# A change to a kernel

A Trainium2 kernel in raw Bass. Each change is traced through the code before it is run; then its result is given, and at the end why.

## The inputs

From the reference program:

~~~python
D_MODEL = 2048
BATCH = 1
SEQ = 256
DEPTH = 1
N_MIXERS = 3
EPS = 1e-6
GLA_HEADS = 4
GLA_DK = D_MODEL // 2
GLA_DV = D_MODEL
GLA_HK = GLA_DK // GLA_HEADS
GLA_HV = GLA_DV // GLA_HEADS
GLA_RANK = 16
GLA_TAU = 16.0
GLA_CHUNK = 64
GLA_IN = 2 * GLA_DK + 2 * GLA_DV + GLA_RANK
POOL_WINDOWS = (2, 4, 8, 16)
POOL_GROUPS = 4
POOL_GW = D_MODEL // POOL_GROUPS
DIFF_HEADS = 8
DIFF_HD = D_MODEL // DIFF_HEADS // 2
DIFF_VD = 2 * DIFF_HD
Q_BLOCK = 128
REL_BUCKETS = 32
REL_MAX_DIST = 128
FFN_HIDDEN = ((8 * D_MODEL + 3 * 256 - 1) // (3 * 256)) * 256
N_GLA = (DEPTH + 2) // N_MIXERS
N_POOL = (DEPTH + 1) // N_MIXERS
N_DIFF = DEPTH // N_MIXERS
D_HEAD = 128
NSA_HEADS = 8
NSA_KV_GROUPS = 2
NSA_Q_PER_KV = NSA_HEADS // NSA_KV_GROUPS
SB_HEADS = 8
MIX_WIDTH = (NSA_HEADS + SB_HEADS) * D_HEAD
NSA_KV_WIDTH = NSA_KV_GROUPS * D_HEAD
IN_WIDTHS = (NSA_HEADS * D_HEAD,) + (NSA_KV_WIDTH,) * 6 + (NSA_HEADS * 3,) + (SB_HEADS * D_HEAD,) * 3
IN_COLS = sum(IN_WIDTHS)
def setup_inputs(seed=0):
    out = dict(first_inputs(seed))
    for name, value in second_inputs(seed + 1).items():
        if name != "x":
            out[name + "_2"] = value
    return out
def setup_inputs(seed=0):
    import zlib
    import numpy as np
    out = dict(_drawn_inputs(seed))
    spreads = {}
    factors = {'gla_b_a': 3.096,
     'gla_g_norm': 5.999,
     't5_table_2': 3.016,
     'norm_mix_2': 5.576,
     'cmp_pos_k_2': 8.0,
     'cmp_pos_v_2': 8.0,
     'norm_mem_q_2': 8.0,
     'norm_mem_kv_2': 8.0,
     'norm_ffn_2': 58.432,
     'norm_final_2': 7.708}
    for name, (base, spread) in spreads.items():
        noise = np.random.default_rng([zlib.crc32(name.encode()), seed]).standard_normal(out[name].shape)
        drawn = base * np.exp(spread * noise) if base else spread * noise
        out[name] = __import__('jax').numpy.asarray(drawn.astype(out[name].dtype))
    for name, factor in factors.items():
        out[name] = (out[name] * factor).astype(out[name].dtype)
    return out
~~~

## The kernel

This version passes the check below. Parts that the changes do not touch are left out, as marked.

~~~python
import math
from contextlib import ExitStack
import numpy as np
import concourse.bass as bass
from concourse import mybir
P = 128
D = 2048
KD = D // P
TOK = 256
TT = TOK // P
GLA_H, GLA_DK, GLA_DV, GLA_RANK = 4, D // 2, D, 16
FFN = ((8 * D + 3 * 256 - 1) // (3 * 256)) * 256
NSA_H, NSA_G, SB_H, DH = 8, 2, 8, 128
NSA_R = NSA_H // NSA_G
CMP_LEN, CMP_STRIDE = 32, 16
N_CMP = (TOK - CMP_LEN) // CMP_STRIDE + 1
BUCKETS, MAX_DIST = 32, 128
MEM_H, N_MEM = 4, 256
PEER_H, PEER_K, PEER_KEYS = 8, 16, 128
PEER_E = PEER_H * PEER_K
NEG = -1e30
EPS = 1e-6
ATT_SCALE = DH ** -0.5
GLA_SCALE = (GLA_DK // GLA_H) ** -0.5
LEVELS = [64, 32, 16, 8, 4, 2, 1]
SB_START, SB_END = 16512, 229368
CH = 512
TILE = 2048
RING = 4
UNIT = TILE // 2
UNITS = 4
ROWS = 8
CHOICES = [(0, 0, 2), (0, 2, 5), (0, 5, 8), (1, 0, 3), (1, 3, 6), (1, 6, 8)]
DOT_ROUNDS = [[(0, 1, 1), (1, 3, 2), (3, 5, 3), (5, 7, 4), (7, 8, None)], [(0, 1, 5), (1, 8, None)]]
FREE = ROWS + 1
T_GLA_IN = 0
T_GLA_OUT = T_GLA_IN + 48
T_GU = T_GLA_OUT + 16
N_GU = 2 * FFN // CH
T_DOWN = T_GU + 4 * N_GU
N_DOWN = FFN // P
T_IN2 = T_DOWN + N_DOWN
T_CMP = T_IN2 + 44
T_OUT2 = T_CMP + 4
T_MEM = T_OUT2 + 16
T_MEMO = T_MEM + 12
T_PQ = T_MEMO + 4
N_TILES = T_PQ + 16
C_ID, C_ONE = 0, 128
C_AFTER = 256
C_SB = C_AFTER + 128
C_CV = C_SB + 384
C_I16 = C_CV + 32
N_KEPT = C_I16 + 16
C_DIAG = N_KEPT
C_LVL = C_DIAG + 128
C_OH = C_LVL + 128 * len(LEVELS)
N_CONST = C_OH + 512
W_G0, W_G1, W_GMIX, W_GMQ, W_GMKV, W_GFFN = 0, 16, 32, 48, 64, 80
W_BA, W_GN = 96, 104
W_GATE = 112
W_POS = W_GATE + 384
W_W2 = W_POS + 64
W_TAB = W_W2 + 256
W_KEPT = W_TAB + 8
W_ALR = W_KEPT
W_A2 = W_ALR + 256
N_PAR = W_A2 + 1024
# ... lines 69 to 93 left out
def gelu(ch, V, ALU, dve, sem, x, tmp, poly, tanh):
    ch.link(V.tensor_tensor(tmp, x, x, ALU.mult))
    ch.link(V.tensor_scalar(tmp, tmp, 0.044715, 1.0, ALU.mult, ALU.add))
    ch.mark(V.tensor_tensor(tmp, tmp, x, ALU.mult), poly)
    dve.wait_ge(sem(tanh), 1)
# ... lines 99 to 112 left out
def hybrid_block(nc, stream, par, consts, xT, memT, subk, gfin_row, u_tab, v_tab, bias_scratch, bias_rows, out, upto=99):
    f32, u32 = mybir.dt.float32, mybir.dt.uint32
    ALU = mybir.AluOpType
    ACT = mybir.ActivationFunctionType
    X = mybir.AxisListType.X
    with ExitStack() as ctx:
        def sb(name, shape, dt=f32):
            return ctx.enter_context(nc.sbuf_tensor(name, shape, dt))
        sems = {}
        def sem(name):
            if name not in sems:
                sems[name] = ctx.enter_context(nc.semaphore(name))
            return sems[name]
        f32r = mybir.dt.float32r
        at = SB_START
        def place(name, shape, dt=f32, at=at):
            return nc.alloc_sbuf_tensor_at(name, shape, dt, offset=at), at + 4 * int(np.prod(shape[1:]))
        rows, _ = place("rows", [P, ROWS, D])
        ring, at = place("ring", [P, RING, TILE], at=at)
        WH, at = place("WH", [P, UNITS, UNIT], f32r, at)
        WL, at = place("WL", [P, UNITS, UNIT], f32r, at)
        XT, at = place("XT", [P, KD, TOK], at=at)
        XR, _ = place("XR", [P, TT, D], at=at)
        HH, at = place("HH", [P, KD, TOK], f32r, at)
# ... lines 137 to 140 left out
        ps = ctx.enter_context(nc.psum_tensor("ps", [P, 8, 512], f32))
        N_ARENA = (SB_END - at) // 4
        ARENA_AT = at
        arena, _ = place("arena", [P, N_ARENA], at=at)
        def split_views(name, at, tiles):
            h, b = place(name + "_h", [P, tiles, TOK], f32r, ARENA_AT + 4 * at)
            l, b = place(name + "_l", [P, tiles, TOK], f32r, b)
            return h, l, (b - ARENA_AT) // 4
        def take(at, *shape, parts=P):
            n = int(np.prod(shape))
            assert at + n <= N_ARENA, (at, n)
            v = arena[0:parts, at:at + n]
            names = "abcd"[:len(shape)]
            if len(shape) > 1:
                v = v.rearrange(f"p ({' '.join(names)}) -> p {' '.join(names)}",
                                **{k: s for k, s in zip(names[1:], shape[1:])})
            return v, at + n
        ident, ones = CO[:, C_ID:C_ID + P], CO[:, C_ONE:C_ONE + P]
# ... lines 159 to 163 left out
        RS = XT
        SC, a = take(a, GLA_H, 3, P)
        TMP, a = take(a, 8, P)
        AT, _ = take(a - 8 * P, TOK, parts=GLA_RANK)
        GC, a = take(a, N_CONST - N_KEPT)
        GP, a = take(a, N_PAR - W_KEPT)
        QP, KP = QPK[:, 0:8, :], QPK[:, 8:16, :]
# ... lines 171 to 177 left out
        KSW, a = take(a, 4, TOK)
        VSW, a = take(a, TT, 4, P)
        QS, a = take(a, SB_H, TOK)
        KS, a = take(a, SB_H, TOK)
        VS, a = take(a, TT, SB_H * P)
        BIAS0, a = take(a, NSA_H, P)
        BIAS1, a = take(a, NSA_H, TOK)
        BIAS = [BIAS0, BIAS1]
        BLK, _ = take(a, 2, CMP_LEN, 2 * N_CMP)
        SBZ, b = take(a, 2, 384)
        SBA, b = take(b, 2, 384)
        SBF, b = take(b, 2, 384)
        SBW, b = take(b, 2, 384)
        L, a = take(a, 2, 4, TOK)
        SQ2, _ = take(a, KD, TOK)
        PT, a = take(a, 2, 1536)
        PTC1, a = take(a, NSA_R, TOK, parts=N_CMP)
        PTC0, _ = take(NSA_H * TOK, NSA_R, TOK, parts=N_CMP)
        PTCS = [PTC0, PTC1]
        GT, a = take(a, TT, 24)
        SM, a = take(a, 512)
        VC, a = take(a, 2, P, parts=N_CMP)
        PC, a = take(a, TT, NSA_H, N_CMP)
        GE, a = take(a, 4, 4 * N_CMP)
        ML, a = take(0, KD, TOK)
        MNH, MNL, _ = split_views("MN", a, KD)
        ME, a = take(a, TT, MEM_H, N_MEM)
        MPT, a = take(a, 2, MEM_H, TOK)
        MOH, MOL, a = split_views("MO", a, MEM_H)
        a = 3 * KD * TOK
        SQ3, a = take(a, KD, TOK)
        MK, a = take(a, MEM_H, TOK)
        MV, a = take(a, TT, MEM_H * P)
        MQ, a = take(a, MEM_H, TOK)
# ... lines 212 to 217 left out
        SQ4, _ = take(a, KD, TOK)
# ... lines 219 to 231 left out
        XN = XR
        JUNK = S2.rearrange("p a b -> p (a b)")
        GROW = SS.rearrange("p a b -> p (a b)")
        FIN = HN
# ... lines 236 to 240 left out
        TI, BI, BH, IDU, STG = (v.bitcast(u32) for v in (TI, BI, BH, IDU, STG))
        full = [sem(f"weight_tile_in_slot{s}") for s in range(RING)]
        hi_done = sem("weight_units_leading_part")
        split = sem("weight_units_split")
        used = sem("weight_units_multiplied")
        pair_free = [sem(f"chunk_pair{s}_read") for s in range(2)]
        c_tanh = sem("gu_tanh_done")
        NORMS = {
# ... lines 249 to 252 left out
        ACT_SQUARES = {"norm0": [0, 1], "norm1": [0, 1, 2], "norm2": [2, 0, 1], "memn": [0, 1], "norm3": [0, 1, 2], "norm4": [0, 1, 2]}
        DVE_SQUARES = {"norm0": [2, 3], "norm1": [3], "norm2": [3], "memn": [2, 3], "norm3": [3], "norm4": [3]}
        def wait_norm(eng, step, name):
            eng.wait_ge(sem(step + "_ready"), NORMS[step].index(name) + 1)
        def wait_square(eng, name, g):
            for side, groups in (("act", ACT_SQUARES), ("dve", DVE_SQUARES)):
                if g in groups[name]:
                    before = sum(len(groups[m]) for m in NORMS["sums"][:NORMS["sums"].index(name)])
                    eng.wait_ge(sem(f"squares_{side}"), before + groups[name].index(g) + 1)
        def norm_group(name, g):
            return 4 * NORMS["sums"].index(name) + g + 1
        class Chain:
            def __init__(self, eng, name):
                self.eng, self.sem, self.n, self.off = eng, sem(name), 0, 0
            def post(self, ins):
                self.n += 1
                ins.then_inc(self.sem, 1)
            def join(self):
                self.eng.wait_ge(self.sem, self.off + self.n)
            def link(self, ins):
                self.post(ins)
                self.join()
            def mark(self, ins, name):
                self.link(ins)
                self.eng.sem_inc(sem(name), 1)
        def half_tile(t, at):
            return t[:, at % UNITS, :]
        def raw_half(u):
            return ring[:, u // 2 % RING, (u % 2) * UNIT:(u % 2 + 1) * UNIT]
        def split_hi(act, u, i=0):
            if u % 2 == 0:
                act.wait_ge(full[u // 2 % RING], 16 * (u // 2 // RING + 1) + i * 32)
            if u >= UNITS:
                act.wait_ge(used, i * 16 + (u - UNITS + 1))
                act.wait_ge(sem("params_in"), 32)
            nc.scalar.activation(half_tile(WH, u), raw_half(u), ACT.Copy).then_inc(hi_done, 1)
        def split_lo(dve, u, i=0):
            dve.wait_ge(hi_done, i * 16 + (u + 1))
            dve.wait_ge(sem("params_in"), 32)
            nc.vector.tensor_tensor(half_tile(WL, u), raw_half(u), half_tile(WH, u).bitcast(f32), ALU.subtract).then_inc(split, 1)
        class Splitter:
            def __init__(self, eng, step):
                self.eng, self.step, self.next = eng, step, 0
            def until(self, tiles):
                while self.next < min(2 * tiles + UNITS, 2 * n_all):
                    self.step(self.eng, self.next)
                    self.next += 1
# ... lines 300 to 306 left out
        def pair(c):
            return ps[:, 2 * (c % 2):2 * (c % 2) + 2, :]
        def pair_sub(c):
            return pair(c).rearrange("p b (s t) -> p (b s) t", t=TOK)
        block = ctx.enter_context(nc.Block())
        @block.sync
        def _(sp):
# ... lines 314 to 318 left out
            for s in range(RING):
                sp.dma_start(ring[:, s, :], stream[s]).then_inc(full[s], 16)
            with sp.Fori(1, n_all // RING) as i:
                for s in range(RING):
                    sp.wait_ge(split, i * (2 * RING) + 2 * (s + 1 - RING))
                    sp.dma_start(ring[:, s, :], stream[bass.ds(i * RING + s, 1)].rearrange("a p n -> (a p) n")).then_inc(full[s], 16)
            if upto < 8:
                sp.wait_ge(sem("end"), 1)
# ... lines 327 to 331 left out
        def _(pe):
            mm = nc.tensor.matmul
            def three(o, pairs, start, stop):
                for n, (l, r) in enumerate(pairs):
                    last = mm(o, l, r, start=start and n == 0, stop=stop and n == 2)
                return last
            def chunk(c, t, rhs, form, tiles=4, i=0, i_pair=0, ready=None):
                xh, xl = rhs
                pe.wait_ge(pair_free[c % 2], c // 2 + 1 + i_pair)
                for u in range(2 * t, 2 * (t + tiles)):
                    if ready and u % 2 == 0:
                        name, count = ready
                        pe.wait_ge(sem(name), count + (u // 2 - t))
                    pe.wait_ge(split, i * 16 + (u + 1))
                    wh, wl = (half_tile(w, u).rearrange("p (k n) -> p k n", k=2) for w in (WH, WL))
                    for k in range(2):
# ... lines 348 to 355 left out
                        else:
                            o = pair(c)
                            for s in range(TT):
                                h, l = xh[:, kt, s * P:(s + 1) * P], xl[:, kt, s * P:(s + 1) * P]
                                last = three(o[:, s, :], ((h, wh[:, k, :]), (h, wl[:, k, :]), (l, wh[:, k, :])),
                                             start=first, stop=end)
                    last.then_inc(used, 1)
            def chunks(c, t, count, rhs, form, ready):
                with pe.Fori(0, count // 2) as i:
                    for j in range(2):
                        chunk(c + j, t + 4 * j, rhs, form, i=i, i_pair=i, ready=ready)
            def square_sum(name, src, groups, bank=4):
                order = (ACT_SQUARES[name] + DVE_SQUARES[name])
                for g in groups:
                    wait_square(pe, name, g)
                    for k in range(4):
                        last = mm(ps[:, bank, 0:TOK], ones, src[:, 4 * g + k, :], start=g == order[0] and k == 0,
                                  stop=g == order[3] and k == 3)
                if groups[-1] == order[3]:
                    last.then_inc(sem("sums_ready"), 1)
            XX = (HH, HL)
# ... lines 377 to 451 left out
            def down(j, i=0, first=False, end=False):
                if j % 4 == 0:
                    pe.wait_ge(sem("ffn_act_split"), i * 2 + (j // 4 + 1))
                for u in range(2 * (T_DOWN + j), 2 * (T_DOWN + j) + 2):
                    pe.wait_ge(split, i * 16 + (u + 1))
                    for m in range(8):
                        s = 8 * (u % 2) + m
                        h, l = half_tile(WH, u)[:, m * P:(m + 1) * P], half_tile(WL, u)[:, m * P:(m + 1) * P]
                        xh, xl = HH[:, j % 8, :], HL[:, j % 8, :]
                        last = three(allo[:, s, :], ((h, xh), (h, xl), (l, xh)),
                                     start=first and s % 2 == 0, stop=end and s % 2 == 1)
                    last.then_inc(used, 1)
            for j in range(8):
                down(j, first=j == 0)
# ... lines 466 to 475 left out
            for tt in range(TT):
                for k in range(KD):
                    last = mm(ps[:, 4, 64 * tt:64 * tt + 24], SQ2[:, k, tt * P:(tt + 1) * P],
                              PA[:, W_GATE + 24 * k:W_GATE + 24 * k + 24], start=k == 0, stop=k == KD - 1)
            last.then_inc(sem("gate_logits"), 1)
            pe.wait_ge(sem("blocks_ready"), 1)
            for kv in range(2):
                for j in range(4):
                    u = 2 * T_CMP + 4 * kv + j
                    pe.wait_ge(split, u + 1)
                    for l in range(8):
                        for part in (WH, WL):
                            last = mm(ps[:, 5 + kv, 0:2 * N_CMP], half_tile(part, u)[:, l * P:(l + 1) * P].bitcast(f32),
                                      BLK[:, kv, 8 * j + l, :], start=j + l == 0 and part is WH, stop=j == 3 and l == 7 and part is WL)
                    last.then_inc(used, 1)
            pe.wait_ge(sem("cmp_gelu"), 1)
            mm(ps[:, 7, 0:2 * N_CMP], PA[:, W_W2:W_W2 + P], GE[:, 0, 0:2 * N_CMP], start=True, stop=True)
            for g in range(NSA_G):
                last = mm(ps[0:N_CMP, 7, P + g * P:P + (g + 1) * P], GE[:, 0, 30 + g * N_CMP:30 + (g + 1) * N_CMP],
                          PA[:, W_W2 + P:W_W2 + 2 * P], start=True, stop=True)
            last.then_inc(sem("cmp_out"), 1)
            if upto < 5:
                return
            pe.wait_ge(sem("cmp_out_read"), 1)
            pe.wait_ge(sem("gates_ready"), 1)
# ... lines 501 to 508 left out
            def nsa_logits(n):
                g, b, tt = n // 4, n // 2 % 2, n % 2
                keys = (tt + 1) * P
                if n >= 2:
                    pe.wait_ge(sem("nsa_logits_read"), n - 1)
                elif n == 1:
                    pe.wait_ge(sem("cmp_logits_read"), 2)
                for r in range(NSA_R):
                    o = ps[:, 2 + 2 * (n % 2) + r // 2, (r % 2) * TOK:(r % 2) * TOK + keys]
                    last = mm(o, QN[:, NSA_R * g + r, tt * P:(tt + 1) * P], KSW[:, 2 * b + g, 0:keys],
                              start=True, stop=True)
                last.then_inc(sem("nsa_logits"), 1)
            def nsa_transposes(n):
                tt = n % 2
                pe.wait_ge(sem("nsa_p"), n + 1)
                pe.wait_ge(sem("transposes_read"), n + 4)
                for st in range(tt + 1):
                    for r in range(NSA_R):
                        last = nc.tensor.transpose(ps[:, 6 + st, r * P:(r + 1) * P], L[:, n % 2, r, st * P:(st + 1) * P], ident)
                last.then_inc(sem("transposes"), 1)
            def cmp_transposes(g, tt):
                n = 2 * g + tt
                pe.wait_ge(sem("cmp_p"), tt + 1)
                if n >= 2:
                    pe.wait_ge(sem("transposes_read"), n - 1)
                for r in range(NSA_R):
                    last = nc.tensor.transpose(ps[0:N_CMP, 6 + n % 2, r * P:(r + 1) * P], PC[:, tt, NSA_R * g + r, :], ident)
                last.then_inc(sem("transposes"), 1)
# ... lines 537 to 541 left out
            for g in range(NSA_G):
# ... lines 543 to 550 left out
                for r in range(NSA_R):
                    o = ps[:, r // 2, (r % 2) * TOK:(r % 2 + 1) * TOK]
                    mm(o, VC[:, g, :], PTCS[g][:, r, :], start=True, stop=False)
                    for b in range(2):
                        mm(o, VSW[:, 0, 2 * b + g, :], PT[:, b, r * TOK:(r + 1) * TOK], start=False, stop=False)
                        last = mm(o[:, P:TOK], VSW[:, 1, 2 * b + g, :], PT[:, b, 1024 + r * P:1024 + (r + 1) * P],
                                  start=False, stop=b == 1)
                last.then_inc(sem("nsa_o"), 1)
            after_mask = CO[:, C_AFTER:C_AFTER + P]
            pe.wait_ge(sem("nsa_o_read"), 2)
            for n in range(SB_H // 2):
                if n == 0:
                    pe.wait_ge(sem("nsa_logits_read"), 8)
                for j in range(2):
                    h = 2 * n + j
                    o = ps[:, j, :]
                    mm(o[:, 0:TOK], KS[:, h, 0:P], QS[:, h, :], start=True, stop=True)
                    last = mm(o[:, TOK:TOK + P], KS[:, h, P:TOK], QS[:, h, P:TOK], start=True, stop=True)
                last.then_inc(sem("sb_z"), 1)
                pe.wait_ge(sem("sb_fail"), n + 1)
                for j in range(2):
                    o = ps[:, 2 + j, :]
                    mm(o[:, 0:TOK], after_mask, SBF[:, j, 0:TOK], start=True, stop=False)
                    mm(o[:, P:TOK], ones, SBF[:, j, TOK:TOK + P], start=False, stop=False)
                    last = mm(o[:, TOK:TOK + P], after_mask, SBF[:, j, TOK:TOK + P], start=False, stop=True)
                last.then_inc(sem("sb_after"), 1)
                pe.wait_ge(sem("sb_w"), n + 1)
                if n:
                    pe.wait_ge(sem("sb_o_read"), n)
                for j in range(2):
# ... lines 581 to 583 left out
                    last = mm(o[:, P:TOK], VS[:, 1, h * P:(h + 1) * P], SBW[:, j, TOK:TOK + P], start=False, stop=True)
                last.then_inc(sem("sb_o"), 1)
            pe.wait_ge(sem("sb_o_read"), 4)
            c = chunk_of["out2"]
# ... lines 588 to 632 left out
            def turn(src, n0):
                for m in range(8):
                    n = n0 + m
                    tt, k0 = m // 4, 4 * (m % 4)
                    if n >= 4:
                        pe.wait_ge(sem("turned_read"), n - 3)
                    for k in range(4):
                        last = nc.tensor.transpose(ps[:, n % 4, k * P:(k + 1) * P], src[:, k0 + k, tt * P:(tt + 1) * P], ident)
                    last.then_inc(sem("turned"), 1)
# ... lines 642 to 650 left out
        def _(pool):
# ... lines 652 to 655 left out
            pool.wait_ge(sem("bias_row_masked"), 1)
            pool.dma_start(bias_scratch, rstd[0:NSA_H, 2:4, :].rearrange("h a b -> h (a b)")).then_inc(sem("bias_stored"), 16)
            pool.wait_ge(sem("bias_stored"), 16)
            row = bass.AP(bias_scratch.tensor, 0, [[0, P], [512, NSA_H], [1, 512]])
# ... lines 660 to 686 left out
            pool.wait_ge(sem("nsa_o"), 2)
# ... lines 688 to 719 left out
        def _(act):
            ch = Chain(act, "act_chain")
            A = nc.scalar.activation
            W = Splitter(act, split_hi)
            def squares(name, src, dst, groups=None):
                for g in ACT_SQUARES[name] if groups is None else groups:
                    A(dst[:, 4 * g:4 * g + 4, :], src[:, 4 * g:4 * g + 4, :], ACT.Square).then_inc(sem("squares_act"), 1)
            def root(name, cols):
                wait_norm(act, "means", name)
                ch.mark(A(cols, cols, ACT.Sqrt), "roots_ready")
            def leading(name, src, dst):
                for g in range(4):
                    act.wait_ge(sem("norm_scaled"), 4 * norm_group(name, g))
                    A(dst[:, 4 * g:4 * g + 4, :], src[:, 4 * g:4 * g + 4, :], ACT.Copy).then_inc(sem("norm_leading"), 1)
# ... lines 734 to 753 left out
            def gla_chunk(n):
                c = 4 + n
                W.until(4 * c + 4)
                act.wait_ge(used, 8 * c + 8)
                if n < 4:
                    ch.link(A(VN[:, :, n * CH:(n + 1) * CH], pair(c), ACT.Copy))
                    act.sem_inc(pair_free[c % 2], 1)
                    act.sem_inc(sem("v_ready"), 1)
                else:
                    m = n - 4
                    ch.mark(A(RS[:, 4 * m:4 * m + 4, :], pair_sub(c), ACT.Tanh, scale=0.5), "r_tanh")
            def level_exp(n):
                act.wait_ge(sem("level_diff"), n)
                ch.mark(A(flat, flat, ACT.Exp), "level_exp")
# ... lines 768 to 780 left out
            for h in range(GLA_H):
                act.wait_ge(sem("gla_y"), h + 1)
                A(HH[:, 4 * h:4 * h + 4, :], QPK[:, 4 * h:4 * h + 4, :], ACT.Copy).then_inc(sem("gla_y_leading"), 1)
            act.dma_start(XT[:, :, :], xT).then_inc(sem("x_in"), 16)
            for n in range(4):
# ... lines 786 to 794 left out
            with act.Fori(0, N_GU // 2) as i:
                for j in range(2):
                    for u in range(2 * (T_GU + 4 * j) + UNITS, 2 * (T_GU + 4 * j + 4) + UNITS):
                        split_hi(act, u, i)
                    act.wait_ge(used, i * 16 + 2 * (T_GU + 4 * j + 4))
                    act.wait_ge(sem("gu_half"), i * 2 + (j + 1))
                    act.wait_ge(sem("params_in"), 32)
                    g = ps[:, 2 * ((c0 + j) % 2), :]
                    A(TH[:, j, :, :], g.rearrange("p (s t) -> p s t", t=TOK), ACT.Tanh, scale=0.5).then_inc(c_tanh, 1)
            act.wait_ge(c_tanh, N_GU)
            with act.Fori(0, N_DOWN // 8) as i:
# ... lines 806 to 820 left out
            for n, form in enumerate("TTTTNTTTTNN"):
                W.until(T_IN2 + 4 * n + 4)
                act.wait_ge(used, 2 * (T_IN2 + 4 * n + 4))
                ch.link(A(dst[n], pair_sub(c + n) if form == "T" else pair(c + n), ACT.Copy))
                act.sem_inc(pair_free[(c + n) % 2], 1)
                act.sem_inc(sem("in2_ready"), 1)
            act.wait_ge(sem("gate_logits"), 1)
            for tt in range(TT):
                ch.link(A(GT[:, tt, :], ps[:, 4, 64 * tt:64 * tt + 24], ACT.Tanh, scale=0.5))
            act.sem_inc(sem("gates_tanh"), 1)
            W.until(T_CMP + 4)
            act.wait_ge(sem("cmp_poly"), 1)
            ch.mark(A(GE[:, 2, :], GE[:, 2, :], ACT.Tanh, scale=math.sqrt(2 / math.pi)), "cmp_tanh")
            act.wait_ge(sem("cmp_out"), 1)
            ch.link(A(GE[:, 1, 0:2 * N_CMP], ps[:, 7, 0:2 * N_CMP], ACT.Copy))
            ch.mark(A(VC[:, :, :], ps[0:N_CMP, 7, P:3 * P].rearrange("p (a b) -> p a b", b=P), ACT.Copy), "cmp_out_read")
            if upto < 5:
                return
            for tt in range(TT):
                act.wait_ge(sem("cmp_sub"), tt + 1)
# ... lines 841 to 847 left out
            def nsa_exp(n):
                tt = n % 2
                keys = (tt + 1) * P
                act.wait_ge(sem("nsa_max"), n + 1)
                for r in range(NSA_R):
                    ch.post(A(L[:, n % 2, r, 0:keys], L[:, n % 2, r, 0:keys], ACT.Exp, bias=SM[:, 8 * (n % 2) + r:8 * (n % 2) + r + 1],
                              accum_out=SM[:, 16 + 8 * (n % 2) + r:16 + 8 * (n % 2) + r + 1]))
                ch.join()
                act.sem_inc(sem("nsa_exp"), 1)
            def nsa_pt(n):
                g, b, tt = n // 4, n // 2 % 2, n % 2
                act.wait_ge(sem("transposes"), 4 + n + 1)
                if n == 4:
                    act.wait_ge(sem("nsa_o"), 1)
                ch.post(A(PT[:, b, 0:1024].rearrange("p (r t) -> p r t", t=TOK)[:, :, tt * P:(tt + 1) * P],
                          ps[:, 6, :].rearrange("p (r t) -> p r t", t=P), ACT.Copy))
                if tt:
                    ch.post(A(PT[:, b, 1024:1536], ps[:, 7, :], ACT.Copy))
                ch.join()
                act.sem_inc(sem("transposes_read"), 1)
            def nsa_o(g):
                act.wait_ge(sem("nsa_o"), g + 1)
                A(HH[:, 4 * g:4 * g + 4, :], ps[:, 0:2, :].rearrange("p b (s t) -> p (b s) t", t=TOK), ACT.Copy).then_inc(sem("attention_leading"), 1)
            nsa_exp(0)
            for n in range(8):
                if n + 1 < 8:
                    nsa_exp(n + 1)
                nsa_pt(n)
                if n == 4:
                    nsa_o(0)
            nsa_o(1)
            for n in range(SB_H // 2):
                act.wait_ge(sem("sb_z"), n + 1)
                ch.mark(A(SBZ, ps[:, 0:2, 0:384], ACT.Copy, scale=ATT_SCALE), "sb_z_read")
                act.wait_ge(sem("sb_abs"), n + 1)
                ch.link(A(SBA, SBA, ACT.Exp, scale=-1.0))
                ch.mark(A(SBA, SBA, ACT.Ln, bias=1.0), "sb_ln")
                act.wait_ge(sem("sb_arg"), n + 1)
                ch.mark(A(SBW, SBW, ACT.Exp), "sb_exp")
                act.wait_ge(sem("sb_o"), n + 1)
                A(HH[:, 8 + 2 * n:10 + 2 * n, :], ps[:, 4, :].rearrange("p (s t) -> p s t", t=TOK), ACT.Copy).then_inc(sem("attention_leading"), 1)
            if upto < 5:
                return
            act.wait_ge(sem("mem_in"), 16)
            squares("memn", ML, SQ3)
            W.until(T_OUT2 + 4)
            root("memn", rstd[:, 1, :])
            leading("memn", SQ3, MNH)
            W.until(T_OUT2 + 12)
            act.wait_ge(sem("norm_split"), norm_group("memn", 3))
# ... lines 898 to 905 left out
            for n, (d, form, name) in enumerate(((MK, "T", "mem_qk_ready"), (MV, "N", "mem_v_ready"), (MQ, "T", "mem_qk_ready"))):
                W.until(T_MEM + 4 * n + 4)
                act.wait_ge(used, 2 * (T_MEM + 4 * n + 4))
                ch.mark(A(d, pair_sub(c + n) if form == "T" else pair(c + n), ACT.Copy), name)
                act.sem_inc(pair_free[(c + n) % 2], 1)
# ... lines 911 to 927 left out
            act.wait_ge(sem("mem_o"), 1)
            A(MOH[:, :, :], ps[:, 4:6, :].rearrange("p b (s t) -> p (b s) t", t=TOK), ACT.Copy).then_inc(sem("mem_o_leading"), 1)
            for n in range(4):
                W.until(T_MEMO + n + 1)
# ... lines 932 to 939 left out
            for n in range(4):
                W.until(T_PQ + 4 * n + 4)
                act.wait_ge(used, 2 * (T_PQ + 4 * n + 4))
                ch.mark(A(PQ[:, 4 * n:4 * n + 4, :], pair_sub(c + n), ACT.Copy), "pq_ready")
                act.sem_inc(pair_free[(c + n) % 2], 1)
# ... lines 945 to 961 left out
        def _(dve):
            ch = Chain(dve, "dve_chain")
            V = nc.vector
            W = Splitter(dve, split_lo)
            def squares(name, src, dst):
                for g in DVE_SQUARES[name]:
                    v = src[:, 4 * g:4 * g + 4, :]
                    V.tensor_tensor(dst[:, 4 * g:4 * g + 4, :], v, v, ALU.mult).then_inc(sem("squares_dve"), 1)
            def rest(whole, lead, low, counter):
                V.tensor_tensor(low, whole, lead.bitcast(f32), ALU.subtract).then_inc(sem(counter), 1)
            def norm(name, src, gain, tmp, H, L, rs):
                bank = 5 if name == "norm3" else 4
# ... lines 974 to 986 left out
            def add_chunk(c, t, n, per, name):
                W.until(t + per * (n + 1))
                dve.wait_ge(used, 2 * (t + per * (n + 1)))
                x = XT[:, 4 * n:4 * n + 4, :]
                ch.mark(V.tensor_tensor(x, x, pair_sub(c + n), ALU.add), name)
                dve.sem_inc(pair_free[(c + n) % 2], 1)
# ... lines 993 to 1031 left out
            def level_q(n):
                dve.wait_ge(sem("level_exp"), n)
                if n >= 2:
                    dve.wait_ge(sem("level_scores"), n)
                if n == 1:
                    ins = V.tensor_tensor(QP[:, :, P:TOK], QK[:, 0:8, P:TOK], E[:, 0, :].rearrange("p (a b) -> p a b", b=P), ALU.mult)
                else:
                    m = LEVELS[n - 2]
                    qp = QP.rearrange("p a (b two m) -> p (a b) two m", two=2, m=m)[:, :, 1, :]
                    qq = QK[:, 0:8, :].rearrange("p a (b two m) -> p (a b) two m", two=2, m=m)[:, :, 1, :]
                    ins = V.tensor_tensor(qp, qq, E[:, 0, :].rearrange("p (a m) -> p a m", m=m), ALU.mult)
                ch.mark(ins, "level_factors_ready_q")
# ... lines 1044 to 1061 left out
            def r_chunk(m):
                c = 8 + m
                dve.wait_ge(sem("r_tanh"), m + 1)
                r = RS[:, 4 * m:4 * m + 4, :]
                ch.link(V.scalar_tensor_tensor(out=r.rearrange("p (a s) t -> p a (s t)", a=2), in0=r.rearrange("p (a s) t -> p a (s t)", a=2),
                                               scalar=1.0, in1=pair(c), op0=ALU.add, op1=ALU.mult))
                dve.sem_inc(pair_free[c % 2], 1)
# ... lines 1069 to 1115 left out
            with dve.Fori(0, N_GU // 2) as i:
                for j in range(2):
# ... lines 1118 to 1122 left out
                    V.scalar_tensor_tensor(out=G2U[:, j, :, :].rearrange("p s t -> p (s t)"), in0=TH[:, j, :, :].rearrange("p s t -> p (s t)"),
                                           scalar=1.0, in1=g, op0=ALU.add, op1=ALU.mult).then_inc(sem("gu_half"), 1)
                    dve.wait_ge(sem("gu_half"), i * 2 + (j + 3))
                    dve.wait_ge(sem("params_in"), 32)
# ... lines 1127 to 1131 left out
            def act_batch(b, i=0):
                if b < 2:
                    dve.wait_ge(used, 2 * T_DOWN)
                else:
                    dve.wait_ge(used, i * 16 + 2 * (T_DOWN + 4 * (b - 1)))
                dve.wait_ge(sem("params_in"), 32)
                rounds = not isinstance(i, int)
                src = AC[:, bass.ds(i * 8 + 4 * b, 4), :] if rounds else AC[:, 4 * b:4 * b + 4, :]
                s = slice(4 * (b % 2), 4 * (b % 2) + 4)
                V.tensor_scalar(HH[:, s, :], src, 1.0, None, ALU.mult).then_inc(sem("ffn_act_leading"), 1)
                dve.wait_ge(sem("ffn_act_leading"), i * 2 + (b + 1))
                dve.wait_ge(sem("params_in"), 32)
# ... lines 1144 to 1155 left out
            W.until(T_IN2)
            dve.wait_ge(used, 2 * T_IN2)
            for n in ACT_SQUARES["norm2"] + DVE_SQUARES["norm2"]:
                x = XT[:, 4 * n:4 * n + 4, :]
# ... lines 1160 to 1174 left out
                                                src[:, :, hi:hi + N_CMP],
                                                pos.rearrange("p (l a) -> p l a", a=1).to_broadcast([P, 16, N_CMP]), ALU.add))
            ch.join()
            dve.sem_inc(sem("blocks_ready"), 1)
            for n in range(4, 11):
                W.until(T_IN2 + 4 * n + 4)
            W.until(T_CMP + 4)
            dve.wait_ge(sem("gates_tanh"), 1)
            ch.mark(V.tensor_scalar(GT, GT, 1.0, 0.5, ALU.add, ALU.mult), "gates_ready")
            dve.wait_ge(used, 2 * (T_CMP + 4))
            h3 = GE[:, 3, :].rearrange("p (a b) -> p a b", a=2)
            ch.link(V.tensor_copy(h3, ps[:, 5:7, 0:2 * N_CMP]))
            gelu(ch, V, ALU, dve, sem, GE[:, 3, :], GE[:, 2, :], "cmp_poly", "cmp_tanh")
            ch.link(V.scalar_tensor_tensor(out=GE[:, 0, :], in0=GE[:, 2, :], scalar=1.0, in1=GE[:, 3, :], op0=ALU.add, op1=ALU.mult))
            ch.mark(V.tensor_scalar(GE[:, 0, :], GE[:, 0, :], 0.5, None, ALU.mult), "cmp_gelu")
            if upto < 5:
                dve.wait_ge(sem("cmp_out_read"), 1)
                dve.wait_ge(sem("bias_in"), 32)
                dve.wait_ge(sem("in2_ready"), 11)
                dve.sem_inc(sem("end"), 1)
                return
# ... lines 1196 to 1222 left out
            def front(n):
                g, b, tt = n // 4, n // 2 % 2, n % 2
                keys = (tt + 1) * P
                dve.wait_ge(sem("nsa_logits"), n + 1)
                if n >= 2:
                    dve.wait_ge(sem("transposes"), 4 + n - 1)
                l = L[:, n % 2, :, 0:keys]
                o = ps[:, 2 + 2 * (n % 2):4 + 2 * (n % 2), :].rearrange("p b (s t) -> p (b s) t", t=TOK)[:, :, 0:keys]
                ch.mark(V.scalar_tensor_tensor(out=l, in0=o, scalar=ATT_SCALE, in1=BIAS[tt][:, NSA_R * g:NSA_R * (g + 1), 0:keys],
                                               op0=ALU.mult, op1=ALU.add), "nsa_logits_read")
                ch.mark(V.tensor_reduce(SM[:, 8 * (n % 2):8 * (n % 2) + 4], l, X, ALU.max, negate=True), "nsa_max")
            def back(n):
# ... lines 1235 to 1245 left out
                dve.sem_inc(sem("nsa_p"), 1)
            def nsa_o(g):
                dve.wait_ge(sem("attention_leading"), g + 1)
                s = slice(4 * g, 4 * g + 4)
                rest(ps[:, 0:2, :].rearrange("p b (s t) -> p (b s) t", t=TOK), HH[:, s, :], HL[:, s, :], "nsa_o_read")
            def sb_o(n):
                dve.wait_ge(sem("attention_leading"), 2 + n + 1)
                s = slice(8 + 2 * n, 10 + 2 * n)
                rest(ps[:, 4, :].rearrange("p (s t) -> p s t", t=TOK), HH[:, s, :], HL[:, s, :], "sb_o_read")
            front(0)
            for n in range(8):
                if n + 1 < 8:
                    front(n + 1)
                back(n)
                if n == 5:
                    nsa_o(0)
            nsa_o(1)
            mask = CO[:, C_SB:C_SB + 384].rearrange("p (a b) -> p a b", a=1).to_broadcast([P, 2, 384])
            for n in range(SB_H // 2):
                dve.wait_ge(sem("sb_z_read"), n + 1)
                if n == 0:
                    dve.wait_ge(sem("nsa_o"), 2)
                ch.mark(V.scalar_tensor_tensor(out=SBA, in0=SBZ, scalar=-1.0, in1=SBZ, op0=ALU.mult, op1=ALU.max), "sb_abs")
                dve.wait_ge(sem("sb_ln"), n + 1)
                ch.link(V.scalar_tensor_tensor(out=SBA, in0=SBZ, scalar=0.0, in1=SBA, op0=ALU.max, op1=ALU.add))
                ch.mark(V.scalar_tensor_tensor(out=SBF, in0=SBA, scalar=-1.0, in1=mask, op0=ALU.mult, op1=ALU.mult), "sb_fail")
                ch.link(V.tensor_tensor(SBZ, SBZ, SBA, ALU.subtract))
                dve.wait_ge(sem("sb_after"), n + 1)
                if n:
                    sb_o(n - 1)
                ch.mark(V.tensor_tensor(SBW, SBZ, ps[:, 2:4, 0:384], ALU.add), "sb_arg")
                dve.wait_ge(sem("sb_exp"), n + 1)
                ch.mark(V.tensor_tensor(SBW, SBW, mask, ALU.mult), "sb_w")
            sb_o(3)
            dve.wait_ge(sem("mem_in"), 16)
            squares("memn", ML, SQ3)
            c = chunk_of["out2"]
            add_chunk(c, T_OUT2, 0, 4, "out2_added")
            norm("memn", ML, W_GMKV, SQ3, MNH, MNL, rstd[:, 1, :])
            for n in range(1, 4):
# ... lines 1286 to 1417 left out
    def tiles(m):
        k, n = m.shape
        kk = 4
        return m.reshape(k // (kk * P), kk, P, n // CH, CH).transpose(3, 0, 2, 1, 4).reshape(-1, P, TILE)
# ... lines 1422 to 1424 left out
    q, kv, sbq = in2[:, :1024], in2[:, 1024:2560].reshape(D, 6, 256), in2[:, 2584:]
# ... lines 1426 to 1440 left out
    for n, kv in enumerate("kv"):
# ... lines 1442 to 1446 left out
def turned(x):
    return np.ascontiguousarray(x.T.reshape(KD, P, -1).transpose(1, 0, 2))
def kernel(**inputs):
# ... lines 1450 to 1466 left out
    args = [nc.dram_tensor(k, a.shape, dt, kind="ExternalInput").ap() for k, a in arrays.items()]
    args.append(nc.dram_tensor("bias_scratch", (NSA_H, 512), dt, kind="Internal").ap())
    args.append(nc.dram_tensor("bias_rows", (P, NSA_H, 512), dt, kind="Internal").ap())
    args.append(nc.dram_tensor("out", (P, TT, D), dt, kind="ExternalOutput").ap())
# ... lines 1471 to 1475 left out
~~~

## The check

Each version is built for the chip and then run in the instruction-level simulator with its race detector on. The run must end, and the outputs must be finite and agree with the reference within bounds. A version can fail by a data race, a semaphore race, a deadlock, NaN or inf, wrong values, a read of memory that it has not written, or a refusal by the build. The simulator fills memory that was never written with NaN and refuses most reads of bytes that still belong to an earlier tile. The race detector takes semaphore waits and drains, with what follows from them, as order. Queue order serves between TensorE's matmuls and transposes, except in the row-tile case below; on another engine it does not order a compute instruction's write after an earlier compute instruction's read, whatever the distance. It also counts as data races, when nothing orders them, two engines on one PSUM bank and 32-partition quadrant, reads included; two matmuls from different row tiles of one tiling mode into one bank and quadrant; and two Pool instructions in which different Q7 cores both read or both write the same 16 partitions, the cores being counted from each operand's start partition. A wait on an engine's compute instruction covers its earlier compute instructions. Most reads of SBUF or PSUM bytes last written under another tensor's name are refused, padding included.

## Change 1, to the kernel above

~~~diff
--- before.py
+++ after.py
@@ -184,7 +184,7 @@
         BIAS1, a = take(a, NSA_H, TOK)
         BIAS = [BIAS0, BIAS1]
         BLK, _ = take(a, 2, CMP_LEN, 2 * N_CMP)
-        SBZ, b = take(a, 2, 384)
+        SBZ, b = take(a, 2, 2, 384)
         SBA, b = take(b, 2, 384)
         SBF, b = take(b, 2, 384)
         SBW, b = take(b, 2, 384)
@@ -199,6 +199,7 @@
         VC, a = take(a, 2, P, parts=N_CMP)
         PC, a = take(a, TT, NSA_H, N_CMP)
         GE, a = take(a, 4, 4 * N_CMP)
+        HID, _ = take(a - 4 * 4 * N_CMP - TT * NSA_H * N_CMP, 2 * P, parts=2 * N_CMP)
         ML, a = take(0, KD, TOK)
         MNH, MNL, _ = split_views("MN", a, KD)
         ME, a = take(a, TT, MEM_H, N_MEM)
@@ -275,11 +276,16 @@
             def mark(self, ins, name):
                 self.link(ins)
                 self.eng.sem_inc(sem(name), 1)
+        def whole(u):
+            return T_CMP <= u // 2 < T_CMP + 4
         def half_tile(t, at):
             return t[:, at % UNITS, :]
         def raw_half(u):
             return ring[:, u // 2 % RING, (u % 2) * UNIT:(u % 2 + 1) * UNIT]
         def split_hi(act, u, i=0):
+            if whole(u):
+                act.sem_inc(hi_done, 1)
+                return
             if u % 2 == 0:
                 act.wait_ge(full[u // 2 % RING], 16 * (u // 2 // RING + 1) + i * 32)
             if u >= UNITS:
@@ -287,6 +293,10 @@
                 act.wait_ge(sem("params_in"), 32)
             nc.scalar.activation(half_tile(WH, u), raw_half(u), ACT.Copy).then_inc(hi_done, 1)
         def split_lo(dve, u, i=0):
+            if whole(u):
+                dve.wait_ge(used, u + 1)
+                dve.sem_inc(split, 1)
+                return
             dve.wait_ge(hi_done, i * 16 + (u + 1))
             dve.wait_ge(sem("params_in"), 32)
             nc.vector.tensor_tensor(half_tile(WL, u), raw_half(u), half_tile(WH, u).bitcast(f32), ALU.subtract).then_inc(split, 1)
@@ -482,12 +492,15 @@
             for kv in range(2):
                 for j in range(4):
                     u = 2 * T_CMP + 4 * kv + j
-                    pe.wait_ge(split, u + 1)
+                    pe.wait_ge(full[u // 2 % RING], 16 * (u // 2 // RING + 1))
                     for l in range(8):
-                        for part in (WH, WL):
-                            last = mm(ps[:, 5 + kv, 0:2 * N_CMP], half_tile(part, u)[:, l * P:(l + 1) * P].bitcast(f32),
-                                      BLK[:, kv, 8 * j + l, :], start=j + l == 0 and part is WH, stop=j == 3 and l == 7 and part is WL)
+                        last = mm(ps[0:2 * N_CMP, 5, kv * P:(kv + 1) * P], BLK[:, kv, 8 * j + l, :], raw_half(u)[:, l * P:(l + 1) * P],
+                                  start=j + l == 0, stop=j == 3 and l == 7)
                     last.then_inc(used, 1)
+            pe.wait_ge(sem("cmp_hidden"), 1)
+            for kv in range(2):
+                last = nc.tensor.transpose(ps[:, 6, kv * 2 * N_CMP:(kv + 1) * 2 * N_CMP], HID[:, kv * P:(kv + 1) * P], ident[0:2 * N_CMP, 0:2 * N_CMP])
+            last.then_inc(sem("cmp_turned"), 1)
             pe.wait_ge(sem("cmp_gelu"), 1)
             mm(ps[:, 7, 0:2 * N_CMP], PA[:, W_W2:W_W2 + P], GE[:, 0, 0:2 * N_CMP], start=True, stop=True)
             for g in range(NSA_G):
@@ -558,15 +571,20 @@
                 last.then_inc(sem("nsa_o"), 1)
             after_mask = CO[:, C_AFTER:C_AFTER + P]
             pe.wait_ge(sem("nsa_o_read"), 2)
-            for n in range(SB_H // 2):
-                if n == 0:
-                    pe.wait_ge(sem("nsa_logits_read"), 8)
+            def sb_z(n):
+                if n:
+                    pe.wait_ge(sem("sb_z_read"), n)
                 for j in range(2):
                     h = 2 * n + j
                     o = ps[:, j, :]
                     mm(o[:, 0:TOK], KS[:, h, 0:P], QS[:, h, :], start=True, stop=True)
                     last = mm(o[:, TOK:TOK + P], KS[:, h, P:TOK], QS[:, h, P:TOK], start=True, stop=True)
                 last.then_inc(sem("sb_z"), 1)
+            pe.wait_ge(sem("nsa_logits_read"), 8)
+            sb_z(0)
+            for n in range(SB_H // 2):
+                if n + 1 < SB_H // 2:
+                    sb_z(n + 1)
                 pe.wait_ge(sem("sb_fail"), n + 1)
                 for j in range(2):
                     o = ps[:, 2 + j, :]
@@ -828,6 +846,8 @@
             for tt in range(TT):
                 ch.link(A(GT[:, tt, :], ps[:, 4, 64 * tt:64 * tt + 24], ACT.Tanh, scale=0.5))
             act.sem_inc(sem("gates_tanh"), 1)
+            act.wait_ge(used, 2 * (T_CMP + 4))
+            ch.mark(A(HID, ps[0:2 * N_CMP, 5, 0:2 * P], ACT.Copy), "cmp_hidden")
             W.until(T_CMP + 4)
             act.wait_ge(sem("cmp_poly"), 1)
             ch.mark(A(GE[:, 2, :], GE[:, 2, :], ACT.Tanh, scale=math.sqrt(2 / math.pi)), "cmp_tanh")
@@ -876,16 +896,30 @@
                 if n == 4:
                     nsa_o(0)
             nsa_o(1)
-            for n in range(SB_H // 2):
+            def sb_z(n):
                 act.wait_ge(sem("sb_z"), n + 1)
-                ch.mark(A(SBZ, ps[:, 0:2, 0:384], ACT.Copy, scale=ATT_SCALE), "sb_z_read")
+                if n >= 2:
+                    act.wait_ge(sem("sb_arg"), n - 1)
+                ch.mark(A(SBZ[:, n % 2, :, :], ps[:, 0:2, 0:384], ACT.Copy, scale=ATT_SCALE), "sb_z_read")
+            def sb_ln(n):
                 act.wait_ge(sem("sb_abs"), n + 1)
                 ch.link(A(SBA, SBA, ACT.Exp, scale=-1.0))
                 ch.mark(A(SBA, SBA, ACT.Ln, bias=1.0), "sb_ln")
+            def sb_o(n):
+                act.wait_ge(sem("sb_o"), n + 1)
+                A(HH[:, 8 + 2 * n:10 + 2 * n, :], ps[:, 4, :].rearrange("p (s t) -> p s t", t=TOK), ACT.Copy).then_inc(sem("attention_leading"), 1)
+            sb_z(0)
+            sb_ln(0)
+            for n in range(SB_H // 2):
+                if n + 1 < SB_H // 2:
+                    sb_z(n + 1)
+                if n:
+                    sb_o(n - 1)
+                if n + 1 < SB_H // 2:
+                    sb_ln(n + 1)
                 act.wait_ge(sem("sb_arg"), n + 1)
                 ch.mark(A(SBW, SBW, ACT.Exp), "sb_exp")
-                act.wait_ge(sem("sb_o"), n + 1)
-                A(HH[:, 8 + 2 * n:10 + 2 * n, :], ps[:, 4, :].rearrange("p (s t) -> p s t", t=TOK), ACT.Copy).then_inc(sem("attention_leading"), 1)
+            sb_o(3)
             if upto < 5:
                 return
             act.wait_ge(sem("mem_in"), 16)
@@ -1181,9 +1215,8 @@
             W.until(T_CMP + 4)
             dve.wait_ge(sem("gates_tanh"), 1)
             ch.mark(V.tensor_scalar(GT, GT, 1.0, 0.5, ALU.add, ALU.mult), "gates_ready")
-            dve.wait_ge(used, 2 * (T_CMP + 4))
-            h3 = GE[:, 3, :].rearrange("p (a b) -> p a b", a=2)
-            ch.link(V.tensor_copy(h3, ps[:, 5:7, 0:2 * N_CMP]))
+            dve.wait_ge(sem("cmp_turned"), 1)
+            ch.link(V.tensor_copy(GE[:, 3, :], ps[:, 6, 0:4 * N_CMP]))
             gelu(ch, V, ALU, dve, sem, GE[:, 3, :], GE[:, 2, :], "cmp_poly", "cmp_tanh")
             ch.link(V.scalar_tensor_tensor(out=GE[:, 0, :], in0=GE[:, 2, :], scalar=1.0, in1=GE[:, 3, :], op0=ALU.add, op1=ALU.mult))
             ch.mark(V.tensor_scalar(GE[:, 0, :], GE[:, 0, :], 0.5, None, ALU.mult), "cmp_gelu")
@@ -1261,19 +1294,24 @@
                     nsa_o(0)
             nsa_o(1)
             mask = CO[:, C_SB:C_SB + 384].rearrange("p (a b) -> p a b", a=1).to_broadcast([P, 2, 384])
+            def sb_abs(n):
+                dve.wait_ge(sem("sb_z_read"), n + 1)
+                z = SBZ[:, n % 2, :, :]
+                ch.mark(V.scalar_tensor_tensor(out=SBA, in0=z, scalar=-1.0, in1=z, op0=ALU.mult, op1=ALU.max), "sb_abs")
+            dve.wait_ge(sem("nsa_o"), 2)
+            sb_abs(0)
             for n in range(SB_H // 2):
-                dve.wait_ge(sem("sb_z_read"), n + 1)
-                if n == 0:
-                    dve.wait_ge(sem("nsa_o"), 2)
-                ch.mark(V.scalar_tensor_tensor(out=SBA, in0=SBZ, scalar=-1.0, in1=SBZ, op0=ALU.mult, op1=ALU.max), "sb_abs")
+                z = SBZ[:, n % 2, :, :]
                 dve.wait_ge(sem("sb_ln"), n + 1)
-                ch.link(V.scalar_tensor_tensor(out=SBA, in0=SBZ, scalar=0.0, in1=SBA, op0=ALU.max, op1=ALU.add))
+                ch.link(V.scalar_tensor_tensor(out=SBA, in0=z, scalar=0.0, in1=SBA, op0=ALU.max, op1=ALU.add))
                 ch.mark(V.scalar_tensor_tensor(out=SBF, in0=SBA, scalar=-1.0, in1=mask, op0=ALU.mult, op1=ALU.mult), "sb_fail")
-                ch.link(V.tensor_tensor(SBZ, SBZ, SBA, ALU.subtract))
-                dve.wait_ge(sem("sb_after"), n + 1)
+                ch.link(V.tensor_tensor(z, z, SBA, ALU.subtract))
+                if n + 1 < SB_H // 2:
+                    sb_abs(n + 1)
                 if n:
                     sb_o(n - 1)
-                ch.mark(V.tensor_tensor(SBW, SBZ, ps[:, 2:4, 0:384], ALU.add), "sb_arg")
+                dve.wait_ge(sem("sb_after"), n + 1)
+                ch.mark(V.tensor_tensor(SBW, z, ps[:, 2:4, 0:384], ALU.add), "sb_arg")
                 dve.wait_ge(sem("sb_exp"), n + 1)
                 ch.mark(V.tensor_tensor(SBW, SBW, mask, ALU.mult), "sb_w")
             sb_o(3)
~~~

### Trace

1. The hunks in order.
- `SBZ` grows from 768 to 1536 words, so `SBA`, `SBF` and `SBW` move up 768 words.
- `HID` is new: 256 words on 30 partitions, starting at `PC`.
- `whole(u)` covers units 2·T_CMP to 2·T_CMP+7. `split_hi` and `split_lo` replace the work on these units with bare `sem_inc` on `hi_done` and `split`.
- PE compression waits on `full`, uses `BLK` as stationary, reads raw ring bytes, writes bank 5 and transposes into bank 6. It adds `cmp_hidden` and `cmp_turned`.
- PE `sb_z` runs one pair ahead.
- ACT copies `HID`; its stick-breaking loop is pipelined.
- DVE copies from bank 6; its loop calls `sb_abs(n+1)` early.

2. Space: do the stretched buffers hit live data? From the common base, `SBZ` is 0–1536, `SBA` 1536–2304, `SBF` 2304–3072 and `SBW` 3072–3840. `L` is 0–2048, `PT` 2048–5120 and `PTC1` 5120–6144. `SBW` therefore ends inside `PT`.
ACT writes only `SBZ`, inside `L`. That follows `sb_z`, which PE issues after its last `L` transposes and NSA matmuls. DVE first writes `SBA` after `dve.wait_ge(sem("nsa_o"), 2)`, when PE has finished reading `PT`. That wait closes the overlap.

3. `HID`: with N_CMP = 15, `GE` is 240 words and `PC` 240. `HID` starts at `PC` and covers all 240 of its words plus `GE[:, 0, 0:16]`.
ACT writes all 256 columns on partitions 0–29 before PE reads them. `GE[:, 0, :]` is written by DVE after `cmp_turned`, and `PC` is filled later. `SQ2` is 4096 words, exactly `PT` plus `PTC1`, so it does not reach `HID`. All are arena views, so the name is the same.

4. Compression arithmetic: stationary `BLK[:, kv, 8*j+l, :]` is 128×30 and moving raw weight is 128×128, both f32. Output is 30×128 at bank 5, columns kv·128.
The kv=0 group stops before kv=1 starts. The second start clears flags but leaves data, by the Trainium skill's PSUM page, so both halves survive. ACT's copy waits `used` ≥ 2·(T_CMP+4), after all eight units.
Each transpose takes 30×128 to 128×30; columns 0–29 and 30–59 give the old k/v order in `GE[:, 3, :]`. Bank 5 is next written by PE after its `cmp_hidden` wait; bank 6 is read by DVE after `cmp_turned`. Values agree.

5. Ring: can PE read a slot too early or after refill? Tile T_CMP+3 is loaded after `split` ≥ 2·T_CMP, and PE waits its `full` value. A refill needs `split` for both units of the tile, and DVE posts each only after `dve.wait_ge(used, u + 1)`. The raw bytes are safe.

6. Deadlock around compression: DVE's `until` for n=10 reaches `next < 2*T_CMP + 4`, so it waits `used` ≥ 2·T_CMP+4. PE needs `blocks_ready`, which DVE posts above that loop, and no `split` for these units.
ACT waits `used` ≥ 2·(T_CMP+4) before its own `until(T_CMP+4)`; PE reaches that from loaded tiles alone. DVE then waits `hi_done` for 2·T_CMP+8, posted after ACT's `HID` copy. No cycle is present.

7. `split` with mixed increments: can the bare increment for 2·T_CMP overtake the subtraction for 2·T_CMP−1? PE multiplies unit 2·T_CMP−1 only after `split` ≥ 2·T_CMP, and `used` ≥ 2·T_CMP+1 follows that. All earlier subtractions have posted. This one is ordered.

8. `hi_done` with mixed increments: is the same true? ACT's `until` for n=9 stops at 2·T_CMP−4. For n=10 it issues activations for 2·T_CMP−4 to 2·T_CMP−1, each with `.then_inc(hi_done, 1)`. It then runs `act.sem_inc(hi_done, 1)` for 2·T_CMP to 2·T_CMP+3.
Nothing stands between the activation for 2·T_CMP−1 and the first bare increment: the `whole` branch returns before the `full` and `used` waits, and no `join` is made.

9. Testing that: ACT's queue is FIFO, but the Trainium skill's PSUM page says semaphore operations are sequencer instructions, which wait only for earlier instructions to be dispatched; an increment on a trailing one is not a completion signal.
Suppose `hi_done` stands at 2·T_CMP−1 with the last activation in flight. The bare increment makes it 2·T_CMP. DVE's `split_lo(2*T_CMP-1)` waits `hi_done` ≥ 2·T_CMP and can pass before `WH` slot 3 is written. The wait meant for the activation can be met by another increment.
DVE is by then in its `W.until` loop for n 4 to 10 and can be parked on this wait. Existing helpers behave otherwise: `mark` calls `link`, which joins, before its `sem_inc`. The remaining doubt is whether the simulator retires `sem_inc` in engine order, in which case the earlier activation would be covered.

10. The far end: bare increments for 2·T_CMP+4 to +7 precede the activations for +8 to +11, and DVE waits there for higher counts. Those increments run with earlier activations long complete, because ACT has joined its later `HID` copy through `ch.mark`. Only the entry boundary is open.

11. Stick-breaking, PE and ACT. n=0: PE posts `sb_z` 1; ACT copies to slot 0 and posts `sb_z_read` 1; PE `sb_z(1)` waits that. n=1: `sb_z(2)` waits `sb_z_read` 2, and ACT's copy into slot 0 waits `sb_arg` ≥ 1, after DVE's last read of slot 0. n=3: no further `sb_z`; ACT runs `sb_o(2)`, the Exp, then `sb_o(3)`.

12. Stick-breaking, DVE. `sb_abs(n+1)` rewrites `SBA` after the linked subtraction has read it. `SBF` at n=1 is rewritten after `sb_after` ≥ 1. `SBW` at n=1 is rewritten after `sb_o(0)`, whose `attention_leading` wait implies PE finished reading it.
For liveness at n=1: DVE `sb_abs(2)` needs ACT `sb_z(2)`, which needs PE `sb_z(2)`, which needs only `sb_z_read` 2. ACT `sb_o(0)` needs PE's n=0 output, already released by `sb_w` 1. Bank 4 is rewritten after `sb_o_read`. The pipeline is sound.

13. Weighing: addresses, values, ring and pipelining hold. The one open place is step 8: `act.sem_inc(hi_done, 1)` for unit 2·T_CMP is unordered with the preceding activation's increment of the same semaphore, so DVE's wait for 2·T_CMP has two possible last increments. The stale read of `WH` is its consequence. The forecast is a semaphore race, with a pass possible if the simulator retires `sem_inc` behind the engine's earlier work.

Verdict before the run: it fails with a semaphore race (chance of passing: 42 in 100).

### Result

The version failed with a semaphore race.

~~~text
SemaphoreRace: Activation (I-11716) increments semaphore 104:weight_units_leading_part from 480 to 481 and is not ordered after DVE (I-13858)'s wait for it >= 477, which can be met by Activation (I-11705) (incremented it to 477) and also by this update: on hardware the wait may pass after either.
~~~

## Trying a fix

Steps 8 and 9 found this: I-11716 is unit 480's bare `act.sem_inc(hi_done, 1)`, 480 to 481. It may overtake units 476 to 479, so DVE's wait for 477 is exposed too. The increment must wait for those activations; `split` already does, through `used`.

~~~diff
--- before.py
+++ after.py
@@ -285,4 +285,5 @@
         def split_hi(act, u, i=0):
             if whole(u):
+                act.wait_ge(hi_done, u)
                 act.sem_inc(hi_done, 1)
                 return
~~~

At u = 480 ACT waits for all 480 earlier increments, so the bare one follows everything DVE's waits for 477 to 480 count. Units 481 to 487 wait on the preceding bare increment. Counts stay the same, and the pending activations need nothing after this wait, so no cycle appears. The remaining risk is a fault hidden behind this one in the compression or stick-breaking code, where the printed waits look sufficient. Chance of passing: 85 in 100.

The patched version passed the check.

The run confirms that the added wait clears the reported race and shows no other fault; the patched version was not run on a chip. The patch cures the fault: at u = 480 it waits for the activations. At 481 to 487 the wait is met by the preceding bare increment and adds nothing. ACT gives up issuing past its unfinished activations at that one point; the change stays whole.

## Why change 1 failed

For a wait for at least a count, where every increment adds 1 as here, another increment is safe only when it is ordered after the wait or after the increments that the wait counted. This bare one was ordered after neither. Before the change, each `hi_done` increment was attached to its activation.

A chip could be harmed. The Trainium skill's PSUM page says a sequencer-only increment can fire while earlier engine work is in flight, so DVE could subtract a stale `WH`. No run showed the bad value itself.

The trace in hindsight. Steps 8 and 9 decided it, and both hold. Step 2's "ACT writes only `SBZ`" is too narrow: ACT also rewrites `SBA` and `SBW` in place, but only after DVE's `sb_abs` and `sb_arg`, so its conclusion stands. Step 12's "needs only `sb_z_read` 2" leaves out PE's program order: PE reaches `sb_z(2)` behind its waits for `sb_fail` 1 and `sb_w` 1. DVE posts both before it reaches `sb_abs(2)`, so that conclusion stands too. Step 9 worked the wait of 480 for unit 479, while the message names the wait of 477 for unit 476, the first of that batch; the mechanism is the same.

Step 9's open doubt, whether the simulator retires `sem_inc` behind the engine's earlier work, is settled: the race detector does not count that as order. Step 7's closure of `split` agrees with the runs: the patched version passed with that semaphore left as it was. Steps 8 and 9 rest on printed lines, while step 3's "`PC` is filled later" rests on lines left out; the patched version showed no second fault.

To carry over. When a bare `sem_inc` shares a semaphore with engine-attached increments, as when it replaces engine work that carried one, check that it is ordered after each consumer's wait that it could meet, or after the increments which that wait counts; otherwise it can meet the wait in their place.
